# A change to a kernel

A Trainium2 kernel in raw Bass. Each change is traced through the code before it is run; then its result is given, and at the end why.

## The inputs

From the reference program:

~~~python
D_MODEL = 1024
BATCH = 1
SEQ = 256
DEPTH = 2
HEAD_DIM = 64
RET_DIM = D_MODEL // 4
RET_HEADS = RET_DIM // HEAD_DIM
RET_CHUNK = 128
SSD_DIM = D_MODEL // 2
SSD_HEADS = SSD_DIM // HEAD_DIM
SSD_GROUPS = 2
SSD_STATE = 64
SSD_CONV = 4
SSD_CHUNK = 128
SSD_CONV_DIM = SSD_DIM + 2 * SSD_GROUPS * SSD_STATE
SWA_DIM = D_MODEL // 4
SWA_HEADS = SWA_DIM // HEAD_DIM
SWA_KV_HEADS = 2
SWA_KV_DIM = SWA_KV_HEADS * HEAD_DIM
WINDOW = 128
REL_BUCKETS = 32
REL_MAX_DIST = WINDOW
MIX_DIM = RET_DIM + SSD_DIM + SWA_DIM
IN_SIZES = (RET_DIM, RET_DIM, RET_DIM, RET_DIM,
            SSD_DIM, SSD_CONV_DIM, SSD_HEADS,
            SWA_DIM, SWA_KV_DIM, SWA_KV_DIM)
IN_DIM = sum(IN_SIZES)
D_FF = 2816
N_EXPERTS = 8
TOP_K = 2
D_FF_EXPERT = 3584
N_DENSE = (DEPTH + 1) // 2
N_MOE = DEPTH // 2
DEEPNORM_ALPHA = (2 * DEPTH) ** 0.25
DEEPNORM_BETA = (8 * DEPTH) ** -0.25
LN_EPS = 1e-5
CHUNK = 64
N_MEM = 256
MLSTM_HEADS = 4
MLSTM_WIDTH = D_MODEL
QKV_BLOCK = 4
MLSTM_CONV = 4
def setup_inputs(seed=0):
    out = dict(first_inputs(seed))
    for name, value in second_inputs(seed + 1).items():
        if name != "x":
            out[name + "_2"] = value
    return out
def setup_inputs(seed=0):
    import zlib
    import numpy as np
    out = dict(_drawn_inputs(seed))
    spreads = {}
    factors = {'conv_b': 3.517,
     'ssd_norm_w': 2.783,
     'sinks': 7.304,
     'router_b': 4.965,
     'ml_conv_b_2': 3.308,
     'ml_norm_g_2': 6.043,
     'ml_skip_2': 8.0,
     'cv_ln_g_2': 4.883,
     'cv_ln_b_2': 5.718,
     'cv_b_pw_2': 3.518,
     'norm_x_2': 8.0,
     'norm_mem_2': 8.0,
     'norm_ffn_2': 2.706,
     'ffn_b_up_2': 2.691,
     'ffn_dw_b_2': 2.776,
     'final_norm_2': 2.786}
    for name, (base, spread) in spreads.items():
        noise = np.random.default_rng([zlib.crc32(name.encode()), seed]).standard_normal(out[name].shape)
        drawn = base * np.exp(spread * noise) if base else spread * noise
        out[name] = __import__('jax').numpy.asarray(drawn.astype(out[name].dtype))
    for name, factor in factors.items():
        out[name] = (out[name] * factor).astype(out[name].dtype)
    return out
~~~

## The kernel

This version passes the check below. Parts that the changes do not touch are left out, as marked.

~~~python
import math
import numpy as np
import concourse.bass as bass
from concourse import mybir
from contextlib import ExitStack
F32 = mybir.dt.float32
F32R = mybir.dt.float32r
I32 = mybir.dt.int32
ACT = mybir.ActivationFunctionType
ALU = mybir.AluOpType
AX = mybir.AxisListType.X
AP = bass.AP
D = 1024
S = 256
# ... lines 15 to 80 left out
N_PAIRS = 11
def downs(p):
    if p < N_PAIRS - 2:
        return (p - 1,) if p else ()
    return {N_PAIRS - 2: (), N_PAIRS - 1: (N_PAIRS - 3,), N_PAIRS: (N_PAIRS - 2, N_PAIRS - 1)}[p]
def u_ffn(wg, wu, wd, up0, key):
    out = []
    for p in range(N_PAIRS + 1):
        if p < N_PAIRS:
# ... lines 90 to 104 left out
def stream_plan(A):
    out = []
    for l in range(2):
# ... lines 108 to 113 left out
        if l == 0:
            out += u_ffn(A["ffn_w_gate"][0], A["ffn_w_up"][0], A["ffn_w_down"][0], 0, "ffn")
# ... lines 116 to 161 left out
def emit_program(nc, ctx, A, out):
# ... lines 163 to 181 left out
    PS = ctx.enter_context(nc.psum_tensor("PS", [128, 8, 512], F32))
# ... lines 183 to 231 left out
    pe_res, act_res, dve_res = sig("pe_res"), sig("act_res"), sig("dve_res")
    act_ffn, dve_ffn = sig("act_ffn"), sig("dve_ffn")
# ... lines 234 to 280 left out
    ring, slot_of, before, held = [0, 1], [], [], {}
# ... lines 282 to 323 left out
    def split_hi(a):
        n = cursor["hi"]
        cursor["hi"] += 1
        if n < len(halved):
            i = halved[n]
            a.wait_ge(*raw[slot_of[i]](i))
            if n >= NH:
                a.wait_ge(*used(halved[n - NH]))
            a.activation(HI[:, n % NH, 0:size(i)], raw_at(i), ACT.Copy).then_inc(*hi.up(i))
    def split_lo(v):
        m = cursor["lo"]
        cursor["lo"] += 1
        if m < len(halved):
            i = halved[m]
            n = size(i)
            v.wait_ge(*hi(i))
            v.tensor_tensor(LO[:, m % NH, 0:n], raw_at(i), HI[:, m % NH, 0:n].bitcast(F32), ALU.subtract).then_inc(
                *lo.up(i))
# ... lines 342 to 425 left out
    def turn(t, parts):
        for d, s_ in parts:
# ... lines 428 to 637 left out
            o += n
        for tile, dst, src in row_dmas:
            if tile:
                a.dma_start(dst, src).then_inc(*par.up())
        a.wait_ge(*dve_front("ones"))
        a.dma_start(relb[0:32, :], A["rel_bias"]).then_inc(*hot.up())
        a.dma_start(HOT[0:33, :], A["cst"][0:33, C_HOT:C_N]).then_inc(*hot.up())
        a.wait_ge(*pe_front("param", 0))
        a.activation(PC[:, 0:128], PS[:, 0, 0:128], ACT.Copy).then_inc(*act_front.up("param", 0))
        a.wait_ge(*pe_front("small"))
        a.activation(posf, PS[:, 2, 128:130], ACT.Copy)
        a.activation(view(dtb, [1, 80]), PS[:, 2, 0:80], ACT.Copy).then_inc(*act_front.up("small"))
        a.wait_ge(*act_front.last())
        a.activation(alog, alog, ACT.Exp).then_inc(*act_front.up("alog"))
        a.wait_ge(*pe_front("param", 1))
        a.activation(PC[:, 128:late_at], PS[:, 1, 0:late_at - 128], ACT.Copy).then_inc(*act_front.up("param", 1))
        for h in range(4):
            a.wait_ge(*pe_front("bias", h))
            a.activation(RB[:, h, :], PS[:, 4 + h % 3, 0:384], ACT.Copy).then_inc(*act_front.up("bias", h))
        split_hi(a)
        split_hi(a)
    def act_rotary(a):
        a.wait_ge(*pool_mix("angle"))
        a.activation(SIN, ang, ACT.Sin).then_inc(*act_front.up("sin"))
        a.activation(COS, ang, ACT.Sin, scale=0.5).then_inc(*act_front.up("cos"))
    def act_bias_out(a):
        a.wait_ge(*act_front("bias", 3))
        a.dma_start(scr[:].rearrange("h p n -> p h n"), RB).then_inc(*bias_out.up())
    def act_bias_in(a):
        a.wait_ge(*bias_out.all())
        scr0 = scr[0, 0:1, 0:1]
        for h in range(4):
            a.dma_start(BT[:, h, :], AP(scr0.tensor, h * 128 * 384 + 127, [[383, 128], [1, 256]])).then_inc(*bias_in.up())
    def pool_rotary(g):
        g.wait_ge(*act_front("small"))
        g.wait_ge(*cst0.all())
        for k in range(2):
            z = g.tensor_scalar(ang[:, k, :], CST[:, C_INV:C_INV + 32], posf[:, k:k + 1], None, ALU.mult)
        z.then_inc(*pool_mix.up())
        g.wait_ge(*pool_mix.last())
        magic = 12582912.0
        g.tensor_scalar(kk, ang, 1.0 / (2 * math.pi), magic, ALU.mult, ALU.add).then_inc(*pool_mix.up())
        g.wait_ge(*pool_mix.last())
        g.tensor_scalar(kk, kk, magic, None, ALU.subtract).then_inc(*pool_mix.up())
        c1 = 6.28125
        c2 = float((np.array([2 * math.pi - c1], np.float32).view(np.uint32) & np.uint32(0xFFFFF000)).view(np.float32)[0])
        for cc in (c1, c2, 2 * math.pi - c1 - c2):
            g.wait_ge(*pool_mix.last())
            g.tensor_scalar(turns, kk, cc, None, ALU.mult).then_inc(*pool_mix.up())
            g.wait_ge(*pool_mix.last())
            g.tensor_tensor(ang, ang, turns, ALU.subtract).then_inc(*pool_mix.up())
        g.wait_ge(*pool_mix.last())
        g.tensor_scalar(ang, ang, math.pi, -math.pi, ALU.min, ALU.max).then_inc(*pool_mix.up("angle"))
    def dve_front_program(v):
        v.memset(ONER, 1.0)
        v.memset(relb[0:64, :], 1.0).then_inc(*dve_front.up("ones"))
        for m in range(8):
            ada_step(v, m)
            if m == 1:
                v.wait_ge(*small.all())
                v.tensor_copy(POSF, POSI).then_inc(*dve_front.up("posrow"))
        split_lo(v)
        dve_ada_first(v, 6)
        split_lo(v)
    def dve_cosine(v):
        v.wait_ge(*act_front("cos"))
        v.tensor_tensor(COS, COS, COS, ALU.mult).then_inc(*dve_front.up())
        v.wait_ge(*dve_front.last())
        v.tensor_scalar(COS, COS, -2.0, 1.0, ALU.mult, ALU.add).then_inc(*dve_front.up("rotary"))
    def act_late_params(a, n):
        if n == 0:
            a.wait_ge(*dve_fm(("f", 0), "lo", 3))
            a.dma_start(WR[:, :, :], A["router_w"][0].rearrange("(c p) n -> p c n", p=128)).then_inc(*misc.up())
        for dst, src in late_dmas[n::7]:
            a.dma_start(dst, src).then_inc(*par_late.up())
    def pe_late_params(t, g):
        if g == 0:
            t.wait_ge(*par_late.all())
        if g == 2:
            t.wait_ge(*act_front("late", 0))
# ... lines 718 to 725 stand in the diff
    DG = ar(5120, 8, 128)
    def dve_diag(v, tag, cols):
        for c in range(8):
            z = v.tensor_scalar(DG[:, c, :], ident, cols[:, c:c + 1], None, ALU.mult)
        z.then_inc(*dve_res.up("diag", tag))
    def pe_rows(t, tag):
        t.wait_ge(*dve_res("diag", tag))
        for h in range(2):
            for c in range(4):
                z = t.matmul(PS[:, h, 128 * c:128 * c + 128], ones, DG[:, 4 * h + c, :], start=True, stop=True)
            z.then_inc(*pe_res.up("rows", tag, h))
    def act_rows(a, tag, dst):
        for h in range(2):
            a.wait_ge(*pe_res("rows", tag, h))
            a.activation(dst[:, 512 * h:512 * h + 512], PS[:, h, :], ACT.Copy).then_inc(*act_res.up("rows", tag, h))
    LNR = ar(2048, 2, 1024)
    GB = ar(4096, 1024)
    TT = ar(0, 2, 1024)
    def sp_gains(s, l, j):
        for q, nm in enumerate(("ln_g", "ln_b")):
            s.dma_start((LG2, LB2)[q] if l + j == 2 else LNR[:, q, :], AP(A[nm].tensor, A[nm].offset + (2 * l + j) * D, [[0, 128], [1, D]])).then_inc(
                *gains.up(l, j, q))
    def act_residual(a, l, j):
        act_rows(a, (l, j), GB)
    def dve_residual(v, l, j, key, between):
        v.wait_ge(*act_res("rows", (l, j), 1))
        for k in range(2):
            for nb in range(2):
                ns, q = slice(512 * nb, 512 * nb + 512), 2 * k + nb
                v.wait_ge(*bank_done(key, q))
                v.tensor_tensor(TT[:, k, ns], PS[:, 4 + q, :], GB[:, ns], ALU.mult).then_inc(*dve_res.up())
                v.wait_ge(*dve_res.last())
                v.scalar_tensor_tensor(X[:, k, ns], X[:, k, ns], ALPHA, TT[:, k, ns], ALU.mult, ALU.add).then_inc(
                    *dve_res.up())
                v.wait_ge(*dve_res.last())
                v.bn_stats(STT[:, k, 6 * nb:6 * nb + 6], X[:, k, ns]).then_inc(*dve_res.up())
            v.wait_ge(*dve_res.last())
            v.bn_aggr(MV[:, k, :], STT[:, k, 0:12]).then_inc(*dve_res.up("var", l, j, k))
        between()
        for k in range(2):
            v.wait_ge(*pool_rs("res", l, j, k))
            for nb in range(2):
                xs = X[:, k, 512 * nb:512 * nb + 512]
                z = v.tensor_scalar(xs, xs, MV[:, k, 0:1], RS[:, k:k + 1], ALU.subtract, ALU.mult)
                z.then_inc(*(dve_res.up("z", l, j, nb) if k else dve_res.up()))
    def dve_gains(v, l, j, k):
        v.wait_ge(*dve_res("z", l, j, 1))
        v.wait_ge(*gains(l, j, 1))
        v.tensor_tensor(X[:, k, :], X[:, k, :], LNR[:, 0, :], ALU.mult).then_inc(*dve_res.up())
        v.wait_ge(*dve_res.last())
        v.tensor_tensor(X[:, k, :], X[:, k, :], LNR[:, 1, :], ALU.add).then_inc(*dve_res.up("x", l, j, k))
    def dve_combine(v, l, j):
        nl, sc, sh = ((0, 32, 24), (1, 8, 0), (1, 32, 24))[2 * l + j]
        v.tensor_tensor(HSC, pcols(f"ln_g{l}{j}", 8), MOD[:, nl, sc:sc + 8], ALU.mult)
        v.tensor_tensor(HSH, pcols(f"ln_b{l}{j}", 8), MOD[:, nl, sc:sc + 8], ALU.mult).then_inc(*dve_res.up())
        v.wait_ge(*dve_res.last())
        v.tensor_tensor(HSH, HSH, MOD[:, nl, sh:sh + 8], ALU.add).then_inc(*dve_res.up("combined", l, j))
    R = ar(6144, 2, 1024)
    SZ = ar(8192, 2, 512)
    XP = ar(9216, 6, 259)
    XC1 = ar(10770, 6, 256)
    QK = ar(12306, 4, 256)
    AVD = ar(13330, 2, 136)
    XS = ar(13602, 2, 512)
    XD = ar(14626, 2, 512)
    QT1 = ar(15650, 4, 256)
    FV, FDT = ar(15650, 256), ar(15906, 256)
    E8 = ar(0, 8, 384)
    RT = ar(3072, 4, 384)
    LG = ar(4608, 4, 384)
    PT1 = ar(9216, 4, 384)
    O8, O8s = ar(15650, 8, 64), ar(16162, 8, 64)
    m8, v8 = SMT[:, 0:8], SMT[:, 8:16]
    DTt, AA, T8, U8, CS, CSN = [SMT[:, 16 + 16 * i:32 + 16 * i] for i in range(6)]
    m4 = SMT[:, 112:116]
    mx, ng, den, ek = [SMT[:, 128 + 8 * i:136 + 8 * i] for i in range(4)]
    def halves(a):
        return a.rearrange("p (t h) -> p t h", t=2)
    def pe_mixer1(t, l):
        if l == 0:
# ... lines 806 to 969 left out
    def act_mixer1(a, l):
# ... lines 971 to 1076 left out
        act_residual(a, l, 0)
# ... lines 1078 to 1088 left out
    def dve_mixer1(v, l):
# ... lines 1090 to 1210 left out
        ada()
        split_lo(v)
        ada()
        v.wait_ge(*act_mix("xs", l, 3))
        v.tensor_tensor(XD.rearrange("p t (h d) -> p t h d", h=8), XS.rearrange("p t (h d) -> p t h d", h=8),
                        view(DTt, [8, 2], [1, 8], [0, 64]), ALU.mult).then_inc(*dve_mix.up("xd", l))
        v.wait_ge(*act_mix("probs", l))
        v.wait_ge(*act_mix("ek", l))
        v.tensor_tensor(den, den, ek, ALU.add).then_inc(*dve_mix.up())
        v.wait_ge(*dve_mix.last())
        v.reciprocal(den, den).then_inc(*dve_mix.up("den", l))
        decay(4)
        decay(5)
        ret_decay(0)
        ret_decay(1)
        ada()
        split_lo(v)
        ada()
        decay(6)
        decay(7)
        ret_decay(2)
        ret_decay(3)
        ada()
        split_lo(v)
        h8 = lambda a: a.rearrange("p t (h d) -> p t h d", h=8)
        v.wait_ge(*dve_mix("xd", l))
        v.tensor_tensor(h8(XS), h8(XS), view(dsk[:, l, :], [0, 2], [1, 8], [0, 64]), ALU.mult).then_inc(*dve_mix.up("skip", l))
        gate(0)
        gate(1)
        ada()
        v.wait_ge(*pe_mix("inner", l))
        po = PS[:, 6, :].rearrange("p (a b) -> p a b", a=8)
        v.tensor_reduce(m8, po, AX, ALU.add).then_inc(*dve_mix.up())
        v.wait_ge(*dve_mix.last())
        v.tensor_scalar(m8, m8, 1.0 / 64, None, ALU.mult).then_inc(*dve_mix.up())
        v.wait_ge(*dve_mix.last())
        v.tensor_tensor(O8, po, every8(m8), ALU.subtract).then_inc(*dve_mix.up())
        v.wait_ge(*dve_mix.last())
        v.tensor_tensor(O8s, O8, O8, ALU.mult).then_inc(*dve_mix.up())
        v.wait_ge(*dve_mix.last())
        v.tensor_reduce(v8, O8s, AX, ALU.add).then_inc(*dve_mix.up())
        v.wait_ge(*dve_mix.last())
        v.tensor_scalar(v8, v8, 1.0 / 64, None, ALU.mult).then_inc(*dve_mix.up("retvar", l))
        v.wait_ge(*act_mix("rg", l))
        v.wait_ge(*pe_mix("pv", l))
        v.wait_ge(*dve_mix("den", l))
        R4 = R[:, :, 768:1024].rearrange("p t (h d) -> p t h d", h=4)
        v.wait_ge(*pool_rs("ret", l))
        v.tensor_tensor(O8, O8, every8(v8), ALU.mult).then_inc(*dve_mix.up())
        v.wait_ge(*dve_mix.last())
        v.tensor_tensor(R[:, :, 0:256], R[:, :, 768:1024], O8.rearrange("p (t h) d -> p t (h d)", t=2),
                        ALU.mult).then_inc(*dve_mix.up("retout", l))
        v.wait_ge(*dve_mix.last())
        v.tensor_tensor(R4, PS[:, 7, :].rearrange("p (t h d) -> p t h d", t=2, h=4), view(den, [4, 2], [1, 4], [0, 64]),
                        ALU.mult).then_inc(*dve_mix.up("swa", l))
        dve_diag(v, (l, 0), MOD[:, l, 16:24])
        v.wait_ge(*dve_mix("skip", l))
        for k in range(2):
            v.wait_ge(*pe_mix("y", l, k))
            v.tensor_tensor(XS[:, k, :], PS[:, 4 + k, :], XS[:, k, :], ALU.add).then_inc(*dve_mix.up())
            v.wait_ge(*act_ev(f"in{l}r2", k))
            v.wait_ge(*dve_mix.last())
            v.tensor_tensor(XS[:, k, :], XS[:, k, :], SZ[:, k, :], ALU.mult).then_inc(*dve_mix.up("gated", l, k))
        split_lo(v)
        ada()
        v.wait_ge(*pool_rs("ssd", l))
        v.tensor_tensor(R[:, :, 256:768].rearrange("p t (g d) -> p t g d", g=2),
                        XS.rearrange("p t (g d) -> p t g d", g=2), view(m4, [2, 2], [1, 2], [0, 256]),
                        ALU.mult).then_inc(*dve_mix.up("ssd", l))
        dve_fm_scaled(v, ("mix", l), [2, 3, 0, 1], X2H, X2L, lambda c: pcol(f"ssd_norm{l}", c - 2) if 2 <= c < 6 else None,
                      MIXED)
        if l == 1:
            dve_combine(v, 1, 0)
            v.wait_ge(*dve_res("combined", 1, 0))
            dve_diag(v, "scale", HSC)
        split_lo(v)
        if l == 1:
            v.wait_ge(*pe_res("rows", "scale", 1))
            dve_diag(v, "shift", HSH)
        split_lo(v)
# ... lines 1291 to 1303 stand in the diff
    HF = ar(7168, 2, 512)
    PD = ar(4096, 2, 4, 258)
    CV = ar(6160, 2, 4, 256)
    def pe_ffn(t, key, tag, free_g, free_u, done, before_end, paired=False):
        n = 0
        for p in range(N_PAIRS + 1):
            if p < N_PAIRS:
                for half, nm in ((0, "g"), (1, "u")):
                    i, b = CH[key + nm][p], (p % 2) * 2 + half
                    t.wait_ge(*lo(i))
                    if p > 1:
                        t.wait_ge(*(free_u(p - 2) if half else free_g(p - 2)))
                    if p + half == 0:
                        for q in range(4):
                            t.wait_ge(*dve_fm(tag, "lo", q))
                            mm_fm(t, i, b, X1H, X1L, 0, (2 * q, 2 * q + 1))
                    else:
                        mm_fm(t, i, b, X1H, X1L, 0, range(8))
                    mm_fm(t, i, b, X1H, X1L, 1, range(8)).then_inc(*used.up(i))
                    done(n, p)
                    n += 1
            if p == N_PAIRS and paired:
                before_end()
                pair = CH[key + "d"][N_PAIRS - 2:]
                for q, i in zip(downs(p), pair):
                    t.wait_ge(*lo(i))
                    t.wait_ge(*dve_ffn(key, "lo", q))
                mm_down_pair(t, pair, lambda n, c: RH3[:, (N_PAIRS - 2 + n) % 3, c, :],
                             lambda n, c: RL3[:, (N_PAIRS - 2 + n) % 3, c, :], [4, 5, 6, 7], key + "d").then_inc(
                    *used.up(pair[1]))
            for q in downs(p) if p < N_PAIRS or not paired else ():
                i = CH[key + "d"][q]
                t.wait_ge(*lo(i))
                t.wait_ge(*dve_ffn(key, "lo", q))
                if q == N_PAIRS - 1:
                    before_end()
                mm_down(t, i, lambda c: RH3[:, q % 3, c, :], lambda c: RL3[:, q % 3, c, :], [4, 5, 6, 7], q == 0,
                        q == N_PAIRS - 1, key + "d").then_inc(*used.up(i))
                done(n, p)
                n += 1
    def act_hidden(a, key, p, src):
        a.wait_ge(*dve_ffn(key, "hid", p))
        if p > 2:
            a.wait_ge(*used(CH[key + "d"][p - 3]))
        a.activation(RH3[:, p % 3].rearrange("p c n -> p (c n)"), src, ACT.Copy).then_inc(*act_ffn.up(key, "hi", p))
    def dve_hidden(v, key, p, src):
        v.wait_ge(*act_ffn(key, "hi", p))
        v.tensor_tensor(RL3[:, p % 3].rearrange("p c n -> p (c n)"), src,
                        RH3[:, p % 3].rearrange("p c n -> p (c n)").bitcast(F32), ALU.subtract).then_inc(
            *dve_ffn.up(key, "lo", p))
    def ada_of(n):
        return ADA1 + n - (n > 8) - (n > 17) - (n > 26)
    MEM, MSQ, MT = ar(8192, 2, 1024), ar(10240, 2, 1024), ar(13602, 8, 256)
    MEM_BANKS = (0, 1, 3, 2)
    mem_cols = nc.dram_tensor("scr_mem", [128, 2048], F32)
    def sp_memory(s):
        s.wait_ge(*dve_ada("step", len(ADA) - 1))
        for k in range(2):
            s.dma_start(MEM[:, k, :], A["mem_2"][0, 128 * k:128 * k + 128, :]).then_inc(*mem_in.up(k))
    def act_memory_squares(a):
        act_squares(a, MEM, lambda k, ns: MSQ[:, k, ns], lambda q: mem_in(1), "mem")
    def dve_memory(v):
        v.wait_ge(*pool_rs("rms", "mem"))
        dve_scale(v, MEM, MEM, RSM, "mem")
    def pe_memory(t):
        t.wait_ge(*dve_two("normed", 1, "mem"))
        t.wait_ge(*act_res("rows", (0, 1), 1))
        for cp in range(4):
            if cp > 1:
                t.wait_ge(*act_front("late", (1, 2)[cp - 2]))
            turn(t, [(PS[:, MEM_BANKS[cp], 256 * ci + 128 * tt:256 * ci + 128 * tt + 128],
                      MEM[:, tt, 128 * (2 * cp + ci):128 * (2 * cp + ci) + 128])
                     for ci in range(2) for tt in range(2)]).then_inc(*pe_fm.up("mem", cp))
    def act_memory(a):
        for cp in range(4):
            a.wait_ge(*pe_fm("mem", cp))
            a.activation(MT[:, 2 * cp:2 * cp + 2, :], PS[:, MEM_BANKS[cp], :].rearrange("p (c n) -> p c n", c=2),
                         ACT.Copy).then_inc(*act_fm.up("mem", cp))
        a.wait_ge(*act_fm("mem", 3))
        a.dma_start(mem_cols[:], MT.rearrange("p c n -> p (c n)")).then_inc(*mem_out.up())
    def sp_memory_cols(s, l):
        s.wait_ge(*mem_out.all())
        s.wait_ge(*pe_two("scores", 3, l))
        s.dma_start(MF.rearrange("p c n -> p (c n)"), mem_cols[:]).then_inc(*mf_in.up(l))
    def act_memory_cols(a, l):
        a.wait_ge(*mf_in(l))
        for c in range(8):
            z = a.activation(MF[:, c, :], MF[:, c, :], ACT.Copy, scale=pcol(f"norm_mem{l}", c))
        z.then_inc(*act_two.up("memory", l))
    def pe_ffn1(t):
        def done(n, p):
            if n in (9, 18, 28):
                t.wait_ge(*dve_ffn("ffn", "hid", p - 1))
# ... lines 1397 to 1402 stand in the diff
        pe_to_fm(t, ("f", 0), X, [2, 3], lambda nb: dve_res("z", 0, 0, nb))
        pe_ffn(t, "ffn", ("f", 0), lambda p: act_ffn("ffn", "silu", p) if p not in (2, 5) else dve_ada("mod", 3 + p // 3),
               lambda p: dve_ffn("ffn", "hid", p), done, before_end, True)
    def act_ffn1(a):
        a.wait_ge(*dve_res("combined", 0, 0))
        act_fm_biased(a, ("f", 0), [2, 3], ACT.Identity, lambda c: HSC[:, c:c + 1], lambda c: HSH[:, c:c + 1])
# ... lines 1409 to 1415 stand in the diff
            a.activation(SG[:, p % 2, :], PS[:, (p % 2) * 2, :], ACT.Silu).then_inc(*act_ffn.up("ffn", "silu", p))
            act_hidden(a, "ffn", p, HF[:, p % 2, :])
            if 3 <= p < 10:
# ... lines 1419 to 1429 stand in the diff
            if n in (10, 19):
                dve_ada_sum(v, 2 + n // 9, 2 * ((p + 1) % 2))
            split_lo(v)
            if n < 27 and n not in (8, 17, 26):
                ada_step(v, ada_of(n))
        def hidden(p):
            v.wait_ge(*act_ffn("ffn", "silu", p))
            v.wait_ge(*used(CH["ffnu"][p]))
            v.tensor_tensor(HF[:, p % 2, :], SG[:, p % 2, :], PS[:, (p % 2) * 2 + 1, :], ALU.mult).then_inc(
                *dve_ffn.up("ffn", "hid", p))
            dve_hidden(v, "ffn", p, HF[:, p % 2, :])
        dve_fm_biased(v, ("f", 0), X1H, X1L)
        split_lo(v)
        done(0, 0)
        done(1, 0)
        hidden(0)
        for p in range(1, N_PAIRS - 1):
            done(3 * p - 1, p)
            done(3 * p, p)
            hidden(p)
            if p < N_PAIRS - 2:
                done(3 * p + 1, p)
# ... lines 1452 to 1466 stand in the diff
    PP, PG, PGT = ar(8448, 2, 2, 128), ar(8960, 2, 2, 128), ar(9472, 2, 256)
    SGm, HFm = ar(9984, 2, 512), ar(11008, 2, 512)
    YE = ar(12032, 2, 1024)
    GB2, LG2, LB2 = ar(14080, 1024), ar(15104, 1024), CST[:, C_DEC:C_DEC + 1024]
    CMP, CM2 = ar(9984, 2, 8, 8), ar(10112, 2, 8, 8)
    SCR, SHR = ar(12032, 1024), ar(13056, 1024)
    GH = X1H[:, :, :].rearrange("p a b -> p (a b)").rearrange("p (s c n) -> p s c n", s=2, c=8)
    GL = X1L[:, :, :].rearrange("p a b -> p (a b)").rearrange("p (s c n) -> p s c n", s=2, c=8)
    RHm = X2H[:, :, :].rearrange("p a b -> p (a b)").rearrange("p (s c n) -> p s c n", s=4, c=4)
    RLm = X2L[:, :, :].rearrange("p a b -> p (a b)").rearrange("p (s c n) -> p s c n", s=4, c=4)
    def pe_router(t):
        t.wait_ge(*act_res("rows", "gate", 1))
        for cp in range(4):
            if cp % 2 == 0:
                t.wait_ge(*dve_res("z", 1, 0, cp // 2))
            turn(t, [(PS[:, cp, 256 * ci + 128 * tt:256 * ci + 128 * tt + 128],
                      X[:, tt, 128 * (2 * cp + ci):128 * (2 * cp + ci) + 128])
                     for ci in range(2) for tt in range(2)]).then_inc(*pe_moe.up("xf", cp))
        t.wait_ge(*act_moe("xf", 3))
        t.wait_ge(*misc.all())
        for k in range(2):
            for c in range(8):
                z = t.matmul(PS[:, 0, 8 * k:8 * k + 8], XF[:, c, 128 * k:128 * k + 128], WR[:, c, :], start=(c == 0),
                             stop=(c == 7))
        z.then_inc(*pe_moe.up("logits"))
        t.wait_ge(*dve_moe("picked"))
        t.matmul(PS[:, 1, 0:8], tri, RK[:, 0, :], start=True, stop=True)
        t.matmul(PS[:, 1, 8:16], ones, RK[:, 0, :], start=True, stop=False)
        t.matmul(PS[:, 1, 8:16], tri, RK[:, 1, :], start=False, stop=True)
        t.matmul(PS[:, 1, 16:24], ones, RK[:, 0, :], start=True, stop=False)
        t.matmul(PS[:, 1, 16:24], ones, RK[:, 1, :], start=False, stop=True).then_inc(*pe_moe.up("ranked"))
    def act_router(a):
        a.wait_ge(*dve_res("combined", 1, 0))
        for cp in range(4):
            a.wait_ge(*pe_moe("xf", cp))
            for ci in range(2):
                c = 2 * cp + ci
                z = a.activation(XF[:, c, :], PS[:, cp, 256 * ci:256 * ci + 256], ACT.Identity, bias=HSH[:, c:c + 1],
                                 scale=HSC[:, c:c + 1])
            z.then_inc(*act_moe.up("xf", cp))
        a.wait_ge(*dve_moe("shifted"))
        a.activation(GG, GG, ACT.Exp).then_inc(*act_moe.up("exp"))
    def dve_router(v):
        v.wait_ge(*act_res("rows", "shift", 1))
        v.wait_ge(*dve_res("z", 1, 0, 1))
        for k in range(2):
            z = v.tensor_tensor(HM[:, k, :], X[:, k, :], SCR, ALU.mult)
        z.then_inc(*dve_moe.up())
        v.wait_ge(*dve_moe.last())
        for k in range(2):
            z = v.tensor_tensor(HM[:, k, :], HM[:, k, :], SHR, ALU.add)
        z.then_inc(*dve_moe.up("hm"))
        for cp in (1, 3):
            v.wait_ge(*pe_moe("xf", cp))
        dve_gains(v, 1, 0, 0)
        v.wait_ge(*pe_moe("logits"))
        v.tensor_tensor(LGT, PS[:, 0, 0:16].rearrange("p (k n) -> p k n", k=2), view(rbias, [0, 2], [1, 8]),
                        ALU.add).then_inc(*dve_moe.up())
        v.wait_ge(*dve_moe.last())
        mine, other = view(LGT, [8, 2], [1, 8], [0, 8]), view(LGT, [8, 2], [0, 8], [1, 8])
        low = view(CST[:, C_LOW:C_LOW + 64], [0, 2], [8, 8], [1, 8])
        v.tensor_tensor(CMP, other, mine, ALU.is_gt)
        v.tensor_tensor(CM2, other, mine, ALU.is_equal).then_inc(*dve_moe.up())
        v.wait_ge(*dve_moe.last())
        v.tensor_tensor(CM2, CM2, low, ALU.mult).then_inc(*dve_moe.up())
        v.wait_ge(*dve_moe.last())
        v.tensor_tensor(CMP, CMP, CM2, ALU.add).then_inc(*dve_moe.up())
        v.wait_ge(*dve_moe.last())
        v.tensor_reduce(RK, CMP, AX, ALU.add).then_inc(*dve_moe.up())
        v.wait_ge(*dve_moe.last())
        v.tensor_scalar(RK, RK, 1.5, None, ALU.is_lt).then_inc(*dve_moe.up("picked"))
        v.tensor_reduce(m1, LGT, AX, ALU.max).then_inc(*dve_moe.up())
        v.wait_ge(*dve_moe.last())
        v.tensor_tensor(GG, LGT, view(m1, [1, 2], [0, 8]), ALU.subtract).then_inc(*dve_moe.up("shifted"))
        dve_gains(v, 1, 0, 1)
        v.wait_ge(*act_moe("exp"))
        v.tensor_tensor(GG, GG, RK, ALU.mult).then_inc(*dve_moe.up())
        v.wait_ge(*dve_moe.last())
        v.tensor_reduce(den2, GG, AX, ALU.add).then_inc(*dve_moe.up())
        v.wait_ge(*dve_moe.last())
# ... lines 1547 to 1639 left out
    def pe_moe_program(t):
# ... lines 1641 to 1644 left out
        for n in range(7 * NEXP + 1):
            x, b = n // 7, n % 7
            for q, nm in ((0, "g"), (1, "u")) if x < NEXP else ():
                bk = 2 * q + n % 2
                for k in range(2):
# ... lines 1650 to 1653 left out
                    if k == 0 and n > 1:
                        t.wait_ge(*(dve_moe("hid", n - 2) if q else act_moe("silu", n - 2)))
# ... lines 1656 to 1683 left out
    def pe_turn_hidden(t, n):
        t.wait_ge(*dve_moe("hid", n))
        if n > 0:
            t.wait_ge(*dve_moe("hidlo", n - 1))
        turn(t, [(PS[:, 4, 128 * j:128 * j + 128], HFm[:, n % 2, 128 * j:128 * j + 128]) for j in range(4)]).then_inc(
            *pe_moe.up("hid", n))
    def act_hidden_moe(a, n):
        a.wait_ge(*pe_moe("hid", n))
        if n > 2:
            a.wait_ge(*used(CH[f"moe{(n - 3) // 7}d"][2 * ((n - 3) % 7) + 1]))
        a.activation(RHm[:, n % 3], PS[:, 4, :].rearrange("p (c n) -> p c n", c=4), ACT.Copy).then_inc(
            *act_moe.up("hid", n))
    def dve_hidden_moe(v, n):
        v.wait_ge(*act_moe("hid", n))
        v.tensor_tensor(RLm[:, n % 3], PS[:, 4, :].rearrange("p (c n) -> p c n", c=4), RHm[:, n % 3].bitcast(F32),
                        ALU.subtract).then_inc(*dve_moe.up("hidlo", n))
    def act_moe_program(a):
# ... lines 1701 to 1705 left out
        for n in range(7 * NEXP + 1):
# ... lines 1707 to 1711 left out
            if x < NEXP:
                split_hi(a)
                a.wait_ge(*used(CH[f"moe{x}g"][2 * b + 1]))
                if n > 1:
                    a.wait_ge(*dve_moe("hid", n - 2))
# ... lines 1717 to 1724 left out
    def dve_moe_program(v):
# ... lines 1726 to 1733 left out
        for n in range(7 * NEXP + 1):
# ... lines 1735 to 1739 left out
            if x < NEXP:
# ... lines 1741 to 1746 left out
                if n > 1:
                    v.wait_ge(*pe_moe("hid", n - 2))
                v.tensor_tensor(HFm[:, n % 2, :], SGm[:, n % 2, :], PS[:, 2 + n % 2, :], ALU.mult).then_inc(
                    *dve_moe.up("hid", n))
# ... lines 1751 to 1814 left out
    def pe_rest_body(t):
        t.wait_ge(*dve_moe("y", 7))
        i = 0
        for x in range(NEXP):
# ... lines 1819 to 1828 left out
            for b_ in range(7):
                if b_ > 0:
                    t.wait_ge(*dve_rest("hid", x, b_ - 1))
# ... lines 1832 to 1839 left out
                t.wait_ge(*dve_rest("hid", x, b_))
                turn(t, [(PS[:, 3, 128 * j:128 * j + 128], H1[:, 128 * j:128 * j + 128]) for j in range(4)]).then_inc(
                    *pe_rest.up("hid", x, b_))
                t.wait_ge(*act_rest("hid", x, b_))
# ... lines 1844 to 1860 left out
    def act_rest_body(a):
        a.wait_ge(*dve_moe("y", 7))
        for x in range(NEXP):
# ... lines 1864 to 1869 left out
            for b_ in range(7):
                a.wait_ge(*pe_rest("chunk", 42 * x + 6 * b_ + 3))
                a.activation(H1, PS[:, 0, :], ACT.Silu).then_inc(*act_rest.up("silu", x, b_))
                a.wait_ge(*pe_rest("hid", x, b_))
                a.activation(HT2, PS[:, 3, :].rearrange("p (c n) -> p c n", c=4), ACT.Copy).then_inc(
                    *act_rest.up("hid", x, b_))
# ... lines 1876 to 1880 left out
    def dve_rest_body(v):
        for x in range(NEXP):
# ... lines 1883 to 1886 left out
            for b_ in range(7):
                v.wait_ge(*act_rest("silu", x, b_))
                v.tensor_tensor(H1, H1, PS[:, 1, :], ALU.mult).then_inc(*dve_rest.up("hid", x, b_))
# ... lines 1890 to 1964 left out
    def pe_layer2(t, l):
# ... lines 1966 to 2169 left out
        pe_to_fm(t, ("nf", l), XN, [4, 5, 6, 7], lambda nb: dve_two("normed", nb, "ffn", l))
# ... lines 2171 to 2175 left out
    def act_layer2(a, l):
# ... lines 2177 to 2339 left out
        act_squares(a, X, xn, lambda q: dve_two("attx", q, l), "ffn", l)
# ... lines 2341 to 2344 left out
        for p in range(N_PAIRS):
            for q, nm in ((0, "g"), (1, "u")):
                a.wait_ge(*used(CH[key + nm][p]))
                if p > 1:
                    a.wait_ge(*dve_ffn(key, "conv", p - 2, q))
# ... lines 2350 to 2354 left out
                if q == 0:
                    a.wait_ge(*dve_ffn(key, "conv", p, 0))
# ... lines 2357 to 2359 left out
            if 0 < p < N_PAIRS - 2:
# ... lines 2361 to 2363 left out
    def dve_layer2(v, l):
# ... lines 2365 to 2601 left out
        dve_rms(v, X, XN, "ffn", l)
# ... lines 2603 to 2606 left out
        for p in range(N_PAIRS):
            for q in range(2):
                v.wait_ge(*act_ffn(key, "pad", p, q))
                for ci in range(2):
                    c = 22 * q + 2 * p + ci
                    s_, dst = PD[:, p % 2, 2 * q + ci, :], CV[:, p % 2, 2 * q + ci, :]
                    v.tensor_scalar(dst, s_[:, 0:256], pcol(f"ffn_dw_w{l}", c), pcol(f"ffn_dw_b{l}", c), ALU.mult,
                                    ALU.add).then_inc(*dve_ffn.up())
                    v.wait_ge(*dve_ffn.last())
                    v.scalar_tensor_tensor(dst, s_[:, 1:257], pcol(f"ffn_dw_w{l}", 44 + c), dst, ALU.mult,
                                           ALU.add).then_inc(*dve_ffn.up())
                    v.wait_ge(*dve_ffn.last())
                    z = v.scalar_tensor_tensor(dst, s_[:, 2:258], pcol(f"ffn_dw_w{l}", 88 + c), dst, ALU.mult, ALU.add)
                z.then_inc(*dve_ffn.up(key, "conv", p, q))
# ... lines 2621 to 2623 left out
            v.wait_ge(*dve_ffn(key, "conv", p, 1))
            v.wait_ge(*act_ffn(key, "silu", p))
            v.tensor_tensor(hv, hv, CV[:, p % 2, 0:2, :], ALU.mult).then_inc(*dve_ffn.up(key, "hid", p))
            dve_hidden(v, key, p, hv.rearrange("p c n -> p (c n)"))
            split_lo(v)
            if 0 < p < N_PAIRS - 2:
# ... lines 2630 to 2708 left out
    def gpsimd_program2(g):
        pool_last_norm(g)
        for l in range(2):
# ... lines 2712 to 2720 left out
            pool_rms(g, "ffn", l)
# ... lines 2722 to 2831 left out
~~~

## The check

Each version is built for the chip and then run in the instruction-level simulator with its race detector on. The run must end, and the outputs must be finite and agree with the reference within bounds. A version can fail by a data race, a semaphore race, a deadlock, NaN or inf, wrong values, a read of memory that it has not written, or a refusal by the build. The simulator fills memory that was never written with NaN and refuses most reads of bytes that still belong to an earlier tile.

## Change 1, to the kernel above

~~~diff
--- before.py
+++ after.py
@@ -718,8 +718,8 @@
         turn(t, [(PS[:, 2 + g % 2, 128 * (i - 4 * g):128 * (i - 4 * g) + r], PR2(i)[0:r, :])
                  for i in range(4 * g, min(4 * g + 4, 10)) for r in (min(128, late_n - 128 * i),)]).then_inc(
             *pe_front.up("late", g))
-    def act_late_columns(a):
-        for g in range(3):
+    def act_late_columns(a, parts):
+        for g in parts:
             o, n = late_at + 512 * g, min(512, late_n - 512 * g)
             a.wait_ge(*pe_front("late", g))
             a.activation(PC[:, o:o + n], PS[:, 2 + g % 2, 0:n], ACT.Copy).then_inc(*act_front.up("late", g))
@@ -1291,13 +1291,13 @@
         if l == 1:
             v.wait_ge(*pe_res("rows", "shift", 1))
             dve_diag(v, "gate", MOD[:, 1, 40:48])
-        split_lo(v)
         def last_sum():
             if l == 0:
                 dve_ada_sum(v, 2, 1)
                 v.wait_ge(*dve_ada("mod", 2))
                 dve_combine(v, 0, 0)
         dve_residual(v, l, 0, f"out{l}", last_sum)
+        split_lo(v)
     RH3 = X2H[:, :, :].rearrange("p a b -> p (a b)").rearrange("p (s c n) -> p s c n", s=4, c=2)
     RL3 = X2L[:, :, :].rearrange("p a b -> p (a b)").rearrange("p (s c n) -> p s c n", s=4, c=2)
     SG = ar(6144, 2, 512)
@@ -1397,6 +1397,7 @@
                 pe_ada_sum(t, 2 + n // 9, 2 * ((p + 1) % 2))
         def before_end():
             t.wait_ge(*dve_ada("mod", 5))
+            t.wait_ge(*dve_ffn("ffn", "hid", N_PAIRS - 1))
             pe_late_params(t, 0)
             pe_late_params(t, 1)
             pe_rows(t, (0, 1))
@@ -1409,7 +1410,8 @@
         split_hi(a)
         for p in range(N_PAIRS):
             split_hi(a)
-            split_hi(a)
+            if p < N_PAIRS - 1:
+                split_hi(a)
             a.wait_ge(*used(CH["ffng"][p]))
             if p > 1:
                 a.wait_ge(*dve_ffn("ffn", "hid", p - 2))
@@ -1419,11 +1421,13 @@
                 act_late_params(a, p - 3)
             if 0 < p < N_PAIRS - 2:
                 split_hi(a)
+        split_hi(a)
         act_memory_squares(a)
         split_hi(a)
+        act_residual(a, 0, 1)
+        act_late_columns(a, (0, 1))
         split_hi(a)
-        act_residual(a, 0, 1)
-        act_late_columns(a)
+        act_late_columns(a, (2,))
         act_memory(a)
     def dve_ffn1(v):
         def done(n, p):
@@ -1452,15 +1456,15 @@
             if p in (1, 2):
                 dve_gains(v, 0, 0, p - 1)
         split_lo(v)
-        split_lo(v)
-        hidden(N_PAIRS - 1)
         dve_ada_sum(v, 5, 2)
         dve_diag(v, (0, 1), MOD[:, 0, 40:48])
         dve_combine(v, 0, 1)
+        hidden(N_PAIRS - 1)
         split_lo(v)
         split_lo(v)
         dve_memory(v)
         dve_residual(v, 0, 1, "ffnd", lambda: None)
+        split_lo(v)
     HM = ar(6144, 2, 1024)
     RK, RP, RP2, GG, LGT = [ar(8192 + 16 * i, 2, 8) for i in range(5)]
     m1, den2, CNT = ar(8272, 2), ar(8274, 2), ar(8280, 8)
~~~

### Trace

1. Hunks in order.
 - `act_late_columns` takes `parts`: PC columns, banks 2 and 3.
 - `dve_mixer1`: one `split_lo` goes from before `last_sum` to after `dve_residual`, both layers.
 - `before_end`: new PE wait on `hid` 10.
 - `act_ffn1`: at p=10 one `split_hi` instead of two, one after the loop; residual and late groups 0, 1 move ahead of the last `split_hi`, late 2 follows it.
 - `dve_ffn1`: one `split_lo` removed before `hidden(10)`, one added after `dve_residual`; ada sum 5, the diagonal (DG) and combine (HSC, HSH) move ahead of `hidden(10)`.

2. Split counts. ACT before: 1 + 22 + 8 + 2 = 33. After: 1 + 21 + 8 + 1 + 1 + 1 = 33. DVE before: 1 + 28 (`done` 0..27) + 4 = 33; after: 29 + 1 + 2 + 1 = 33. `downs` gives PE 33 chunks: g9, u9 = 26, 27; g10, u10, d8 = 28, 29, 30; d9, d10 = 31, 32. The cursors leave the function as before.

3. Does PE's down pair need a low half issued only after `dve_residual`? DVE has made 32 splits before the residual. With a lead of L chunks on entry they reach index 31+L, and d10 is 32, so L ≥ 1 is needed. The front makes two splits on each engine, and this phase makes 33 for 33, which fits L = 2. The mixer's counts are left out. With L = 2, the split before the sum is chunk 31, those after `hidden(10)` are 32 and 33, and the last is 34, in the next phase. The pair does not wait on it.

4. High halves, with L = 2 and the spacing that fits it, NH = 3: at p=0 ACT splits 3 and 4 on used 0 and 1; at p=5, 17 and 18 on used 14 and 15; at p=10, 31 on used 28 (g10). Chunk 32 now follows `act_hidden` 10 and needs used 29 (u10), which PE does without it. Chunk 33 follows the squares as before and needs d8. Chunk 34 needs the pair; PE reaches it with lo(32), hidden lo 10 and rows. None waits for ACT's chunk 34, so no cycle there.

5. Can ada sum 5 before `hidden(10)` block? PE writes it at n=28, after g10, waiting `hid` 9, into bank 2. DVE has issued `hidden(9)` by then. PE goes on to u10 in bank 1 without needing the diagonal. No loop.

6. Does the earlier diagonal expose banks 0 and 1? `pe_rows` writes them; g10 and u10 live there. The diagonal used to follow `hidden(10)` and no longer does. The added `t.wait_ge(*dve_ffn("ffn", "hid", N_PAIRS - 1))` restores that: `hid` 10 completes after reading bank 1 and itself waits for silu 10, the bank 0 reader. The Trainium skill's PSUM page says two engines collide per bank and quadrant, reads included, so this wait carries the weight. Late banks 2 and 3 are covered by `mod` 5 and `hid` 9.

7. Could that wait hang? `hidden(10)` needs u10 and silu 10, both ahead of `before_end`. The diagonal precedes it in DVE order. Closed.

8. Memory of the moved writes: DG is 5120..6143; SG starts at 6144, HF at 7168; GB is 4096..5119. No overlap with live tiles of `hidden(10)`. HSC and HSH were last read to form the FFN input, ordered long before g10. `hidden` and combine share no bytes.

9. ACT tail: `act_residual` waits PE rows; late 0 and 1 follow PE's late groups. Late 2 needs PE's group 2, which waits act late 0, now issued earlier. `pe_memory` waits late 1 for bank 3 and late 2 for bank 2; both remain. The split between them waits only for the pair, which precedes `pe_memory`.

10. Mixer move: `dve_residual` waits out-chunk banks. With lead 2 the moved split is the second chunk of the next phase, so the out chunks are all split. Its raw slot stays occupied longer; the slot table is left out. A two-slot ring would delay the chunk after next, in layer 0 needed by ACT after `combined`, which the residual produces there. The mem load cannot sit behind lo(34), since lo(33) already depended on the squares.

11. LO slot reuse: `split_lo` waits hi(i), which waits used of the chunk NH earlier. Delay does not weaken it.

12. The riskiest new access is PE rows into banks 0 and 1, closed by the added `hid` 10 wait. The remaining doubt is the unseen lead and the raw-slot placement across the residuals. The forecast is a pass.

Verdict before the run: it passes the check (chance of passing: 80 in 100).

### Result

The version passed the check. It also gave the right result on a Trainium2 chip.

## Why change 1 passed

A near version failed with a data race:

~~~text
PsumBankConflict: PSUM bank conflict (core 0): PE WRITE(PS) and the earlier Activation READ(PS) both use PSUM bank 0, partitions 0-31, and nothing orders them: the earlier instruction is Activation instruction #201 and engine PE is only synchronized with Activation instructions through #200.
Prior Instruction I-1397 : ACT Activation wait:S[dve_ffn]>=17 out=[dt.float32@AR_set+6144:[[16680, 128], [1, 512]]] in=[dt.float32@PS_set:[[4096, 128], [1, 512]], 0, 1, 0] func=ActivationFunctionType.Silu  update:S[act_ffn]++1
[cut]
~~~

From that version to this one:

~~~diff
--- before.py
+++ after.py
@@ -1398,4 +1398,5 @@
         def before_end():
             t.wait_ge(*dve_ada("mod", 5))
+            t.wait_ge(*dve_ffn("ffn", "hid", N_PAIRS - 1))
             pe_late_params(t, 0)
             pe_late_params(t, 1)
~~~

The change moves `dve_diag(v, (0, 1), MOD[:, 0, 40:48])` ahead of `hidden(N_PAIRS - 1)`. `pe_rows` waits only for that diagonal and then writes banks 0 and 1, where g10 and u10 lie. Before the move, DVE issued the diagonal after `hidden(10)`, whose `dve_hidden` waits for `act_hidden`, and that waits for `hid` 10. The diagonal's signal therefore implied that silu 10 and the product were done.

In this version `t.wait_ge(*dve_ffn("ffn", "hid", N_PAIRS - 1))` gives PE that order directly: `hid` 10 follows the read of bank 1 and waits for silu 10, the reader of bank 0.

The near version differs only in lacking this line. Its message names an earlier Silu reading PS bank 0 and writing AR 6144, which is SG slot 0, with `S[dve_ffn]>=17`. DVE raises `dve_ffn` twice per pair, so `hid` 8 is 2·8 + 1 = 17, the wait of p=10. The PE write is likely the first `pe_rows` matmul, since the late groups use banks 2 and 3; the message does not name it. The code gives the missing order. The message and the PSUM page give the rule that two engines on one bank and quadrant must be ordered.

The trace in hindsight. The forecast was right. Step 6 decided it: it named `pe_rows` into banks 0 and 1, the old order through the diagonal, and the added wait, which are what the near version's message bears out. The split counts recount to 33 and 33 on each engine, d10 is index 32, and the high half after the p=10 body waits for u10 at index 29. Step 9 is too narrow in one place: the split between the late groups waits for the raw load of its chunk as well as for the pair, since `split_hi` begins with `a.wait_ge(*raw[slot_of[i]](i))`. Steps 3, 4 and 10 rested on a lead of two and on NH = 3, inferred because the lines that fix them are left out, and step 10 took a two-slot ring, of which only the starting value `[0, 1]` is printed. The pass settles that the moved splits neither deadlock nor race here; it does not confirm those inferred values.

To carry over. When a producer's signal is moved ahead of work that reads PSUM, check whether a later TensorE write into those banks relied on that signal to know the reads were done, and find the wait that now orders it.
